# A change to a kernel

A Trainium2 kernel in raw Bass. Each change is traced through the code before it is run; then its result is given, and at the end why.

## The inputs

From the reference program:

~~~python
D_MODEL = 1024
BATCH = 1
SEQ = 256
DEPTH = 2
CHUNK = 64
Q_BLOCK = 128
ROPE_THETA = 500000.0
NORM_EPS = 1e-6
N_MIXERS = 2
DA_HEADS = 8
DA_HEAD_DIM = D_MODEL // (2 * DA_HEADS)
DA_ROT = DA_HEAD_DIM // 4
MLA_HEADS = 16
MLA_Q_RANK = 384
MLA_KV_RANK = 256
MLA_NOPE = 64
MLA_ROPE = 32
MLA_V = 64
FFN_HIDDEN = 2816
CONV_WIDTH = 3
N_DA_LAYERS = (DEPTH + N_MIXERS - 1) // N_MIXERS
N_MLA_LAYERS = DEPTH // N_MIXERS
N_CONV_LAYERS = (DEPTH + N_MIXERS - 1) // N_MIXERS
N_ATTN_LAYERS = DEPTH // N_MIXERS
N_HEADS = 16
N_KV_HEADS = 4
HEAD_DIM = D_MODEL // N_HEADS
GROUP = N_HEADS // N_KV_HEADS
WINDOW = 128
BLOCK = 128
NEG_INF = -1e30
N_BUCKETS = 32
MAX_DISTANCE = 128
PEER_HEADS = 8
N_KEYS = 128
N_EXPERTS = N_KEYS * N_KEYS
PEER_TOPK = 16
QUERY_DIM = 256
SUB_DIM = QUERY_DIM // 2
PEER_CHUNK = 128
RMS_EPS = 1e-6
_drawn_inputs = setup_inputs
def setup_inputs(seed=0):
    out = dict(first_inputs(seed))
    for name, value in second_inputs(seed + 1).items():
        if name != "x":
            out[name + "_2"] = value
    return out
def setup_inputs(seed=0):
    import zlib
    import numpy as np
    out = dict(_drawn_inputs(seed))
    spreads = {}
    factors = {'attn_norm_g': 2.85,
     'ffn_norm_g': 4.421,
     'da_subln_g': 4.836,
     'mla_q_norm_g': 8.0,
     'mla_kv_norm_g': 8.0,
     'ffn_conv_b': 4.578,
     'final_norm_g': 4.127,
     'attn_norm_g_2': 8.0,
     'attn_sink_2': 8.0,
     'rel_bias_2': 8.0,
     'ffn_norm_g_2': 8.0,
     'peer_w_q_2': 3.814,
     'peer_subkeys_2': 3.816,
     'peer_u_2': 4.225,
     'peer_v_2': 3.794,
     'final_norm_g_2': 2.879}
    for name, (base, spread) in spreads.items():
        noise = np.random.default_rng([zlib.crc32(name.encode()), seed]).standard_normal(out[name].shape)
        drawn = base * np.exp(spread * noise) if base else spread * noise
        out[name] = __import__('jax').numpy.asarray(drawn.astype(out[name].dtype))
    for name, factor in factors.items():
        out[name] = (out[name] * factor).astype(out[name].dtype)
    return out
~~~

## The kernel

This version passes the check below. Parts that the changes do not touch are left out, as marked.

~~~python
from contextlib import ExitStack
import numpy as np
import concourse.bass as bass
from concourse import mybir
ALU = mybir.AluOpType
ACT = mybir.ActivationFunctionType
AX = mybir.AxisListType
F32 = mybir.dt.float32
F32R = mybir.dt.float32r
U32 = mybir.dt.uint32
P = 128
T = 256
# ... lines 13 to 80 left out
LEAD = 38
# ... lines 82 to 87 left out
def program(nc, I, consts, hot, laid_columns, laid_rows, out):
    plan = {}
    at = [0, 0]
    def linear(name, blocks, groups):
        plan[name] = (at[0], at[1])
# ... lines 93 to 99 left out
    linear("mla_in", 6, 2)
# ... lines 101 to 111 left out
    linear("gqa_qkv", 12, 3)
# ... lines 113 to 121 left out
    for b in range(2):
        sizes[plan["mla_in"][0] + 4 + b] = 4 * 160
# ... lines 124 to 132 left out
    def v_block(layer, i):
        B = plan[f"peer{layer}"][0] + LEAD
        if i < LEAD - 1:
            return B + i
        return B + 2 * i - LEAD + 2 - (1 if i == P - 1 else 0)
    with ExitStack() as ctx:
# ... lines 139 to 161 left out
        Ah = sb("Ah", [P, 2, T], F32R)
        Al = sb("Al", [P, 2, T], F32R)
# ... lines 164 to 168 left out
        gl = sb("gl", [P, 2, T])
        kept = sb("kept", [P, KEPT - IN_X - 20, T])
        Af = kept[:, 0:2, :]
# ... lines 172 to 196 left out
        def lead_row(layer, j):
# ... lines 198 to 206 left out
            return gl[:, j % 2, :]
# ... lines 208 to 210 left out
        def S(name):
            if name not in sems:
                sems[name] = ctx.enter_context(nc.semaphore(name))
            return sems[name]
        raw_in = [S(f"raw_in{i}") for i in range(RING)]
        hi_made, lo_made, split_used = S("hi_made"), S("lo_made"), S("split_used")
# ... lines 217 to 261 left out
        da.S, da.PT = view(12288, 16, 384), view(18432, 4, 384)
# ... lines 263 to 279 left out
        mla.S, mla.PT = view(17728, 16, 384), view(23872, 8, 384)
# ... lines 281 to 298 left out
        gqa.S, gqa.PT = view(7168, 16, 512), view(23552, 4, 512)
# ... lines 300 to 340 left out
        G = view(0, P, T)
# ... lines 342 to 348 left out
        for name, kcs in (("n0", 8), ("oda", 8), ("n1", 8), ("n2", 8), ("mcq", 3), ("mck", 2), ("omla", 8), ("n3", 8),
# ... lines 350 to 353 left out
        for i, (name, adds, j) in enumerate((("n0", 0, 0), ("n1", 4, 0), ("n2", 8, 1), ("n3", 12, 1), ("f0", 16, 2), ("n4", 20, 2),
                                             ("n5", 24, 3), ("n6", 28, 4), ("n7", 32, 4), ("f1", 36, 5))):
            norms[name] = (i, adds, j)
        halves = {name: 2 * n for n, name in enumerate(("n1", "n2", "n3", "n5", "n6", "n7", "f1"))}
        BEHIND = ("n0", "n2", "n6")
# ... lines 359 to 361 left out
        tcopies = {"da_qkv": 0, "mla_in": 6, "mla_uq": 8, "mla_ukv": 11, "gqa_qkv": 15}
# ... lines 363 to 370 left out
        def _(pe):
# ... lines 372 to 410 left out
            def rows_group(B, G0, per, ncol, k0=0, ex=0, behind=None):
                pair = 2 * (G0 % 2)
                kc, last = k0, k0 + sum(per) - 1
                for b, m in enumerate(per):
                    pe.wait_ge(lo_made, made(B + b) + ex)
# ... lines 416 to 423 left out
                    i.then_inc(split_used, 1)
# ... lines 425 to 427 left out
            def cols_group(B, G0, ex=0):
                pair = 2 * (G0 % 2)
                for b in range(4):
                    pe.wait_ge(lo_made, made(B + b) + ex)
# ... lines 432 to 437 left out
                    i.then_inc(split_used, 1)
                fresh[0] = None
            def paired_group(B, G0, ex=0):
                pair = 2 * (G0 % 2)
                for b in range(4):
                    pe.wait_ge(lo_made, made(B + b) + ex)
# ... lines 444 to 450 left out
                    i.then_inc(split_used, 1)
                fresh[0] = None
            def wide(name, ah, al, kcs, within={}):
# ... lines 454 to 473 left out
                for kc in range(kcs - 2):
# ... lines 475 to 479 left out
                    i.then_inc(split_used, 1)
                if name in ("down0", "down1"):
                    pe.wait_ge(S("act_lo"), 11 * (int(name[-1]) + 1))
                for t in range(TT):
                    for h in range(2):
                        for kc in (kcs - 2, kcs - 1):
# ... lines 486 to 489 left out
                            if t and h:
                                i.then_inc(split_used, 1)
# ... lines 492 to 530 left out
            def attention(a, groups):
# ... lines 532 to 582 left out
                        i = pe.matmul(PS[:, b, t * T:(t + 1) * T], anti,
                                      gqkv[:, t, (GQA_H + GQA_KV) * GQA_DH:(GQA_H + 2 * GQA_KV) * GQA_DH], start=True, stop=True)
                    i.then_inc(aux_full, 1)
                def pairs(s):
                    for j in new_pairs(a, s) if s < a.nsub else ():
                        pair(j)
                def step(s, paired=False):
                    if not paired:
                        pairs(s)
                    if s < a.nsub:
                        scores(s)
                    if 0 <= s - 5 < a.nsub:
                        turn_weights(s - 5)
                    if s == 7:
                        for g in groups:
                            acc_ready(g)
                        if a is gqa:
                            pe.wait_ge(S("v_turned"), 1)
                        if a is da:
                            pe.wait_ge(S("copied_act"), 6)
                            pe.wait_ge(S("copied_dve"), 6)
                    if s >= 7:
                        values(s - 7)
                    elif paired:
                        pairs(s + 1)
                    if a is not da and s >= a.nsub + 5:
                        turn_heads(a, (0,) if s == a.nsub + 5 else (1, 2), bank)
                def rest(first, paired=False):
                    for s in range(first, a.nsub + 7):
                        step(s, paired and s == first)
                    ao = S(f"{nm}_o_read")
                    acc_free[groups[-1]] = acc_free[groups[-1] - 1] = [(ao, 2 * DA_H if a is da else 4)]
                    bank_free[4] = [(ao, 2 * DA_H if a is da else 5)]
# ... lines 616 to 622 stand in the diff
                    n = u_block(layer, i)
                    pe.wait_ge(lo_made, made(n) + ex)
                    if i >= LEAD + 2:
                        pe.wait_ge(h_summed, h0 + i - 1 + exa)
                    elif layer:
                        pe.wait_ge(h_summed, P - LEAD)
                    s = n % RING
                    both = PS[:, 6 + i % 2, :].rearrange("p (c t) -> p c t", c=2)
                    for k in range(KD):
                        if i == LEAD and k % 2 == 0:
                            pe.wait_ge(S("x_low"), 4 * layer + k // 2 + 1)
                        pe.matmul(both, hi[:, s, k * P:(k + 1) * P], xx[:, :, k, :], start=k == 0, stop=False)
                    for k in range(KD):
                        m = pe.matmul(both[:, 0, :], lo[:, s, k * P:(k + 1) * P], xh[:, k, :], start=False, stop=k == KD - 1)
                    m.then_inc(split_used, 1)
# ... lines 638 to 644 stand in the diff
                            ts = slice(t * P, (t + 1) * P)
                            w = slice(h * 512, (h + 1) * 512)
                            m = mm3(PS[:, 2 * ((G0 + h) % 2) + t, :], Ah[:, i % 2, ts], Al[:, i % 2, ts],
                                    hi[:, s, w], lo[:, s, w], i == 0, i == P - 1)
                            if i == P - 1 and not (t and h):
                                m.then_inc(part_summed, 1)
                    m.then_inc(split_used, 1)
                pe.wait_ge(S("lead_gelu"), LEAD * (layer + 1) - 1)
                for i in range(4):
                    values(i)
                for b in range(4, 8):
                    for s, v in bank_free[b]:
                        pe.wait_ge(s, v)
                with pe.Fori(0, (LEAD - 6) // 4, 1) as it:
                    for i in range(4, 8):
                        values(i, it * 4, it * 4)
                values(LEAD - 2)
                for i in (LEAD, LEAD + 1):
                    hidden(i)
                    values(i - 1)
                with pe.Fori(0, (P - LEAD - 2) // 4, 1) as it:
                    for i in range(LEAD + 2, LEAD + 6):
                        hidden(i, it * 8, it * 4)
                        values(i - 1, it * 8, it * 4)
                values(P - 1)
                for h in range(2):
                    acc_free[G0 + h] = [(x_new, xadds[f"peer{layer}"] + 3 + h)]
            def routing(layer):
                wq = f"wq{layer}"
                B, G0 = plan[wq]
                ra, rd = S("rq_act"), S("rq_dve")
                def scores(j):
                    pe.wait_ge(ra, 4 * layer + j + 1)
# ... lines 678 to 694 left out
                def lead(j):
# ... lines 696 to 711 left out
                    if j < THREE:
# ... lines 713 to 720 left out
                        m.then_inc(split_used, 1)
# ... lines 722 to 730 left out
                    m.then_inc(split_used, 1)
# ... lines 732 to 825 left out
            norm("n2")
            rows_linear("mla_in", [([2] * 4, 512, 0), ([4, 4], 160, 0)])
# ... lines 828 to 851 left out
            for layer in range(2):
                if layer:
                    norm("n6")
                    B, G1 = plan["gqa_qkv"]
                    G0 = plan["gqa_wo"][1]
                    step, rest, pairs, turn_v = attention(gqa, (G0, G0 + 1))
                    for g in range(3):
# ... lines 859 to 861 left out
                        acc_free[G1 + g] = [(s, tcopies["gqa_qkv"] + g + 1) for s in tcopy]
# ... lines 863 to 873 left out
        def _(act):
            cp = nc.scalar
            def split(B, size=BLK, ex=0):
                s = B % RING
                act.wait_ge(raw_in[s], landed[B] + 4 * ex)
                if B >= RING:
                    act.wait_ge(split_used, B - RING + 1 + ex)
                cp.activation(hi[:, s, 0:size], raw[:, s, 0:size], ACT.Copy).then_inc(hi_made, 1)
            nxt = [0]
            def splits_to(B):
                while nxt[0] < B:
                    split(nxt[0], sizes.get(nxt[0], BLK))
                    nxt[0] += 1
            def turned(name, gain, first=0, ks=None):
                base, kcs = xt[name]
                for k in range(kcs) if ks is None else ks:
                    if k % 2 == 0:
                        act.wait_ge(aux_full, aux_at[(name, k // 2)])
                        b = aux_bank[(name, k // 2)]
                    sc = 1.0 if gain is None else (pT[:, gain + k:gain + k + 1] if isinstance(gain, int) else gain)
                    cp.activation(xh[:, first + k, :], PS[:, b, (k % 2) * T:(k % 2 + 1) * T], ACT.Copy,
                                  scale=sc).then_inc(xt_hi, 1)
            def norm(name, gain=None):
                i, adds, j = norms[name]
                def scale(t):
                    act.wait_ge(S("rstd_made"), 2 * i + t + 1)
                    cp.activation(XS[:, t, 512:D], X[:, t, 512:D], ACT.Copy, scale=rstd[:, t:t + 1]).then_inc(xs_made, 1)
                def root(t):
                    act.wait_ge(S("half_summed"), halves[name] + t + 1)
                    act.wait_ge(sq_made, 4 * i + 2 * t + 2)
                    cp.activation(ss[:, 6 + t:7 + t], ss[:, 2 * t + 1:2 * t + 2], ACT.Sqrt, bias=eps_half[:, t:t + 1]).then_inc(rt_made, 1)
                whole = name not in ("f0", "f1") + BEHIND
                if not adds:
                    act.wait_ge(S("set_up"), 1)
                cp.activation(small[:, 58:59], ss[:, 4:5], ACT.Sqrt)
                for q, (t, w) in enumerate(quarters):
                    if adds:
                        act.wait_ge(x_new, adds - 3 + q)
                    elif q % 2 == 0:
                        act.wait_ge(S(f"x_in{t}"), 16)
                    cp.activation(XS[:, t, w], X[:, t, w], ACT.Square, scale=0.5 * D ** -0.5,
                                  accum_out=ss[:, q:q + 1]).then_inc(sq_made, 1)
                    if q == (2 if name in ("n6", "f1") else 1):
                        root(0)
                    if q == 2 and whole:
# ... lines 919 to 924 stand in the diff
                if whole:
                    scale(1)
                if gain is not None:
                    turned(name, gain)
            def two_norms(gain):
                i = norms["f0"][0]
                def root_both(t):
                    act.wait_ge(ms_made, 2 * i + 2 * t + 2)
                    cp.activation(rt2[:, t:t + 1], ms2[:, t:t + 1], ACT.Sqrt).then_inc(rt_made, 1)
                def scale(t):
                    act.wait_ge(S("rstd_made"), 2 * i + t + 1)
                    cp.activation(XS[:, t, 512:D], XS[:, t, 512:D], ACT.Copy, scale=rs2[:, t:t + 1]).then_inc(xs_made, 1)
                cp.activation(small[:, 58:59], ss[:, 4:5], ACT.Sqrt)
                for q, (t, w) in enumerate(quarters):
                    act.wait_ge(x_new, norms["f0"][1] - 3 + q)
                    cp.activation(junk[:, t, w], X[:, t, w], ACT.Square, scale=0.5 * D ** -0.5,
                                  accum_out=ss[:, q:q + 1]).then_inc(sq_made, 1)
                    act.wait_ge(S("y_made"), q + 1)
                    cp.activation(junk2[:, t, w], XS[:, t, w], ACT.Square, scale=0.5 * D ** -0.5,
                                  accum_out=sy[:, q:q + 1]).then_inc(sq_made, 1)
                    if q == 1:
                        root_both(0)
                scale(0)
                root_both(1)
                scale(1)
                turned("n4", gain)
                for t in range(TT):
                    cp.activation(ss[:, 6 + t:7 + t], ss[:, 4 + t:5 + t], ACT.Sqrt).then_inc(rt_made, 1)
            def rows_copy(name, g, G0, size, dst, bank_ex=0, ex=0):
                cp.copy(dst(0), PS[:, 2 * (G0 % 2), 0:size]).then_inc(S("copied_act"), 1)
            def attention(a):
                nm = a.name
                w_all = P * len(a.blocks)
# ... lines 958 to 1029 left out
            def after(B):
                act.wait_ge(split_used, B)
# ... lines 1032 to 1055 left out
            def qkv_copy(g, it=0):
                ex = it * 2
                act.wait_ge(split_used, B + 4 * g + 4 + ex * 4)
# ... lines 1059 to 1087 left out
            def ffn(layer, nm, gain):
# ... lines 1089 to 1092 left out
                def conv_a(g, it=0):
                    act.wait_ge(split_used, B + 4 * g + 4 + it * 8)
# ... lines 1095 to 1131 left out
            norm("n2", G_ATTN + KD)
            def rows_linear(name, groups, dst, after=(), normed=None):
# ... lines 1134 to 1140 left out
                def copy(g):
                    act.wait_ge(split_used, ends[g])
# ... lines 1143 to 1156 left out
            copies = tcopies["mla_in"]
# ... lines 1158 to 1168 left out
            rows_linear("mla_in", [([2] * 4, 512, 0), ([4, 4], 160, 0)],
                        lambda t, g: proj[:, t, 0:512] if g == 0 else proj[:, t, 512:672], {0: q_part}, "n2")
# ... lines 1171 to 1179 left out
            for g in range(4):
                act.wait_ge(split_used, B + g + 1)
# ... lines 1182 to 1190 left out
            for g in range(6):
                if g < 5:
                    splits_to(B + 4 * g + 8)
                if g < 2:
                    act.wait_ge(split_used, B + 4 * g + 4)
# ... lines 1196 to 1209 left out
            def routing(layer):
# ... lines 1211 to 1218 left out
                def u_high(j):
                    n = u_block(layer, j)
                    act.wait_ge(raw_in[n % RING], landed[n])
                    if j >= 4:
                        act.wait_ge(split_used, u_block(layer, j - 4) + 1)
                    cp.activation(lead_hi(j), raw[:, n % RING, :], ACT.Copy).then_inc(S("u_high"), 1)
                splits_to(B + 4)
                for g in range(4):
# ... lines 1227 to 1231 left out
                    act.wait_ge(split_used, B + 4 * g + 4)
# ... lines 1233 to 1237 left out
                def lead(j):
                    act.wait_ge(split_used, u_block(layer, j) + 1)
# ... lines 1240 to 1258 left out
                def batch(b):
                    act.wait_ge(aux_full, n0 + b + 1)
                    src = PS[:, 4 + (n0 + b) % 4, :].rearrange("p (t i) -> p t i", t=4)
                    dst = G[:, :, 4 * b:4 * b + 4].rearrange("p i t -> p t i")
# ... lines 1263 to 1281 left out
            def peer(layer, lead):
                B, _ = plan[f"peer{layer}"]
                a0 = layer * P
                M = B + LEAD
                h0 = LEAD * layer
                def gelu(i, exa=0):
                    act.wait_ge(S("h_summed"), (P - LEAD) * layer + i - LEAD + 1 + exa)
                    cp.activation(gl[:, i % 2, :], gl[:, i % 2, :], ACT.Gelu).then_inc(S("gelu_made"), 1)
                def lead_high(i, ex=0):
                    act.wait_ge(S("lead_weighed"), h0 + i + 1 + ex)
                    if i >= 2:
                        act.wait_ge(split_used, v_block(layer, i - 2) + 1 + ex)
                    g = G[:, bass.ds(i + ex, 1), :].rearrange("p a b -> p (a b)")
                    cp.activation(Ah[:, i % 2, :], g, ACT.Copy).then_inc(S("lead_high"), 1)
# ... lines 1296 to 1331 left out
            B, G0 = plan["gqa_qkv"]
            def group_copy(g):
                act.wait_ge(split_used, B + 4 * g + 4)
# ... lines 1335 to 1357 left out
        def _(dve):
# ... lines 1359 to 1370 left out
            def split(B, size=BLK, ex=0):
                s = B % RING
                dve.wait_ge(hi_made, made(B) + ex)
                V.tensor_tensor(lo[:, s, 0:size], raw[:, s, 0:size], hi[:, s, 0:size].bitcast(F32),
                                ALU.subtract).then_inc(lo_made, 1)
# ... lines 1376 to 1384 left out
            def exp_small(x, n, ni, r, p):
                link(V.tensor_scalar(x, x, -87.0, 88.0, ALU.max, ALU.min))
                link(V.tensor_scalar(n, x, 1.0 / float(np.log(2.0)), 12582912.0, ALU.mult, ALU.add))
                link(V.tensor_scalar(n, n, 12582912.0, None, ALU.subtract))
# ... lines 1389 to 1402 left out
            def splits_to(B):
                while nxt[0] < B:
                    split(nxt[0], sizes.get(nxt[0], BLK))
                    nxt[0] += 1
            def turned(name, gain, first=0, ks=None):
                base, kcs = xt[name]
                for k in range(kcs) if ks is None else ks:
# ... lines 1410 to 1413 left out
                    if gain is None:
                        i = V.tensor_tensor(xl[:, first + k, :], src, xhk, ALU.subtract)
                    else:
                        g = pT[:, gain + k:gain + k + 1] if isinstance(gain, int) else gain
                        i = V.scalar_tensor_tensor(xl[:, first + k, :], src, g, xhk, ALU.mult, ALU.subtract)
# ... lines 1419 to 1428 left out
                                    ALU.add).then_inc(ms_made, 1)
            def half_sum(name, t):
                dve.wait_ge(sq_made, 4 * norms[name][0] + 2 * t + 1)
                V.tensor_scalar(eps_half[:, t:t + 1], ss[:, 2 * t:2 * t + 1], EPS / 4, None, ALU.add).then_inc(S("half_summed"), 1)
            def root(name, t):
                i, adds, j = norms[name]
                dve.wait_ge(ms_made, 2 * i + t + 1)
                dve.wait_ge(rt_made, 2 * i + t + 1)
                rsqrt_one(ss[:, 4 + t:5 + t], ss[:, 6 + t:7 + t], rstd[:, t:t + 1], rstd[:, 2 + t:3 + t]).then_inc(S("rstd_made"), 1)
            def scaled(name, t):
                i, adds, j = norms[name]
                dve.wait_ge(S("rstd_made"), 2 * i + t + 1)
                if name == "f1":
                    dve.wait_ge(S("gain_in"), 32)
                    for w in ((slice(0, 512), slice(512, D)) if t else (slice(0, D),)):
                        V.scalar_tensor_tensor(XS[:, t, w], X[:, t, w], rstd[:, t:t + 1], fing[:, w], ALU.mult,
                                               ALU.mult).then_inc(S("final_made"), 1)
                else:
                    V.tensor_scalar(XS[:, t, 0:512], X[:, t, 0:512], rstd[:, t:t + 1], None, ALU.mult).then_inc(xs_made, 1)
            def add_x(name, B_end, then, gain):
                _, G0 = plan[name]
                if "peer" in name:
                    dve.wait_ge(S("x_back"), 16 * (int(name[-1]) + 1))
                for q, (t, w) in enumerate(quarters):
                    if q < 3:
                        dve.wait_ge(part_summed, 3 * list(xadds).index(name) + q + 1)
                    else:
                        mean(then, 0)
                        if "peer" not in name:
                            root(then, 0)
                        dve.wait_ge(split_used, B_end)
                    V.tensor_tensor(X[:, t, w], X[:, t, w], PS[:, 2 * ((G0 + q % 2) % 2) + t, :], ALU.add).then_inc(x_new, 1)
                    if q % 2:
# ... lines 1462 to 1467 stand in the diff
                    root(then, 1)
                    return
                if "peer" in name:
                    root(then, 0)
                scaled(then, 0)
                mean(then, 1)
                root(then, 1)
                scaled(then, 1)
                if gain is not None:
                    turned(then, gain)
            def two_norms(gain):
                i, adds, _ = norms["f0"]
                _, G0 = plan["down1"]
                def add(q):
                    t, w = quarters[q]
                    if q < 3:
                        dve.wait_ge(part_summed, 3 * list(xadds).index("down1") + q + 1)
                    else:
                        dve.wait_ge(split_used, plan["down1"][0] + FT)
                    V.tensor_tensor(X[:, t, w], X[:, t, w], PS[:, 2 * ((G0 + q % 2) % 2) + t, :], ALU.add).then_inc(x_new, 1)
                    dve.wait_ge(x_new, adds - 3 + q)
                    V.tensor_tensor(XS[:, t, w], X[:, t, w], fing[:, w], ALU.mult).then_inc(S("y_made"), 1)
                def means(t):
                    dve.wait_ge(sq_made, 4 * i + 4 * t + 3)
                    V.tensor_scalar(ss[:, 4 + t:5 + t], ss[:, 2 * t:2 * t + 1], ss[:, 2 * t + 1:2 * t + 2], EPS / 4, ALU.add,
                                    ALU.add).then_inc(ms_made, 1)
                    dve.wait_ge(ms_made, 2 * i + 2 * t + 1)
                    link(V.tensor_scalar(tmp2[:, t:t + 1], ss[:, 4 + t:5 + t], EPS, sy[:, 2 * t:2 * t + 1], ALU.mult, ALU.add))
                    dve.wait_ge(sq_made, 4 * i + 4 * t + 4)
                    V.tensor_tensor(ms2[:, t:t + 1], tmp2[:, t:t + 1], sy[:, 2 * t + 1:2 * t + 2], ALU.add).then_inc(ms_made, 1)
                def root_both(t):
                    dve.wait_ge(rt_made, 2 * i + t + 1)
                    rsqrt_one(ms2[:, t:t + 1], rt2[:, t:t + 1], rs2[:, t:t + 1], tmp2[:, t:t + 1]).then_inc(S("rstd_made"), 1)
# ... lines 1501 to 1531 left out
            def rope(x1, x2, cos, sin, t1, t2, o1=None, o2=None):
# ... lines 1533 to 1535 left out
                last([V.tensor_tensor(o1, o1, t2, ALU.subtract), V.tensor_tensor(o2, o2, t1, ALU.add)])
# ... lines 1537 to 1671 left out
            def qkv_copy(g, it=0):
                dve.wait_ge(split_used, B + 4 * g + 4 + it * 8)
# ... lines 1674 to 1682 left out
            def parameters():
# ... lines 1684 to 1691 left out
                link(V.tensor_tensor(neg_lam, lam_sum[:, 1:2], lam_sum[:, 0:1], ALU.subtract))
# ... lines 1693 to 1735 left out
            def ffn(layer):
# ... lines 1737 to 1760 left out
                def lo_out(g, it=0):
                    dve.wait_ge(S("act_hi"), base + g + 1 + it * 2)
                    V.tensor_tensor(actL[:, bass.ds(2 * g + it * 4, 2), :].rearrange("p a b -> p (a b)"), prod[:, g % 2, :],
                                    actH[:, bass.ds(2 * g + it * 4, 2), :].rearrange("p a b -> p (a b)").bitcast(F32),
                                    ALU.subtract).then_inc(S("act_lo"), 1)
# ... lines 1766 to 1792 left out
                wide(f"down{layer}", 22, *(("f0", G_CONV2) if layer else ("n2", G_ATTN + KD)))
            ffn(0)
            def rows_linear(name, groups, dst, after=(), normed=None):
# ... lines 1796 to 1803 left out
                for g in range(len(groups)):
                    if g + 1 < len(groups):
                        one(g + 1)
                    dve.wait_ge(split_used, ends[g])
# ... lines 1808 to 1824 left out
            def q_part():
                dve.wait_ge(S("copied_act"), tcopies["mla_in"] + 1)
                scaled_part(0, 0, MLA_QR)
                splits_to(plan["mla_uq"][0] + 1)
            rows_linear("mla_in", [([2] * 4, 512, 0), ([4, 4], 160, 0)],
                        lambda t, g: proj[:, t, 0:512] if g == 0 else proj[:, t, 512:672], {0: q_part}, "n2")
# ... lines 1831 to 1834 left out
            dve.wait_ge(S("copied_act"), tcopies["mla_in"] + 2)
# ... lines 1836 to 1857 left out
            for g in range(4):
                dve.wait_ge(split_used, B + g + 1)
# ... lines 1860 to 1874 left out
            for g in range(6):
# ... lines 1876 to 1882 left out
                if g in (2, 3):
                    dve.wait_ge(S("mix_read"), 2)
                    dve.wait_ge(split_used, B + 4 * g + 4)
# ... lines 1886 to 1895 left out
                if g >= 4:
                    if g == 5:
                        splits_to(plan["cout"][0] + RING - 1)
                    dve.wait_ge(split_used, B + 4 * g + 4)
# ... lines 1900 to 1906 left out
                    V.tensor_tensor(actL[:, half, :], cvY[:, g - 4], actH[:, half, :].bitcast(F32), ALU.subtract).then_inc(S("mix_lo"), 1)
            wide("cout", 8, "n5", G_FFN2)
            def routing(layer):
# ... lines 1910 to 1927 left out
                for g in range(4):
                    if g < 3:
                        splits_to(B + 4 * g + 8)
                    dve.wait_ge(split_used, B + 4 * g + 4)
# ... lines 1932 to 1950 left out
                V.tensor_tensor(cand2[:, :, :, 0:TOPK], tv, tv[:, :, :, 0:1].to_broadcast([P, TT, PH, TOPK]), ALU.subtract).then_inc(step, 1)
# ... lines 1952 to 1957 left out
                for r, step_p, first in ((ra, TOPK, 0), (rb, CUT, WHOLE * TOPK - WHOLE * CUT)):
                    link(V.tensor_scalar(r, tpf, 1.0 / step_p, -first / step_p - (step_p - 1) / (2.0 * step_p), ALU.mult, ALU.add))
                    link(V.tensor_scalar(r, r, whole, None, ALU.add))
                    link(V.tensor_scalar(r, r, whole, None, ALU.subtract))
# ... lines 1962 to 1965 left out
                V.tensor_tensor(rb, tpf, rows_end[:, 0], ALU.subtract).then_inc(S("places_made"), 1)
# ... lines 1967 to 2000 left out
                def batch(b, ex=0):
                    if b >= HOTS:
                        dve.wait_ge(aux_full, n0 + b - HOTS + 1 + ex)
                    first = oh[:, b % HOTS].rearrange("p c x -> p (c x)")[:, 0:5 * P].rearrange("p (t i) -> p t i", t=5)
                    chosen = (firsts[:, bass.ds(b + ex, 1), :].rearrange("p b t -> p (b t)").unsqueeze(2)
                              .to_broadcast([P, 5, P]))
                    V.tensor_tensor(first, iota5, chosen, ALU.is_equal).then_inc(hot, 1)
                    for k in range(3):
                        t = 4 * b + k + 4 * ex
# ... lines 2010 to 2016 left out
            def peer(layer):
                B, _ = plan[f"peer{layer}"]
                M = B + LEAD
                dve.wait_ge(S("dense_read"), 64 * (layer + 1))
                def weigh_lead(i):
                    dve.wait_ge(S("lead_gelu"), LEAD * layer + i + 1)
                    V.tensor_tensor(G[:, i, :], G[:, i, :], lead_row(layer, i), ALU.mult).then_inc(S("lead_weighed"), 1)
                def x_low(n):
                    w = slice(2 * n, 2 * n + 2)
                    V.tensor_tensor(xl[:, w, :], xw[:, w, :], xh[:, w, :].bitcast(F32),
                                    ALU.subtract).then_inc(S("x_low"), 1)
                def lead_low(i):
                    dve.wait_ge(S("lead_high"), LEAD * layer + i + 1)
                    if i < 2:
                        dve.wait_ge(S("lead_weighed"), LEAD * layer + 4)
                    else:
                        dve.wait_ge(split_used, v_block(layer, i - 2) + 1)
                    V.tensor_tensor(Al[:, i % 2, :], G[:, i, :], Ah[:, i % 2, :].bitcast(F32), ALU.subtract).then_inc(S("a_made"), 1)
                for i in range(8):
                    weigh_lead(i)
                lead_low(0)
                lead_low(1)
                for p in range(3):
                    for i in range(4 * p + 8, 4 * p + 12):
                        weigh_lead(i)
                    split(M + p)
                for p in range(3, LEAD + 3):
                    if 4 <= p < LEAD + 2:
                        lead_low(p - 2)
                    if p + 17 < LEAD:
                        weigh_lead(p + 17)
                    elif p + 13 < LEAD:
                        x_low(p + 17 - LEAD)
# ... lines 2050 to 2056 stand in the diff
                with dve.Fori(0, (P - LEAD - 2) // 2, 1) as it:
                    for x in range(2):
                        add_parts(LEAD + x, it * 2)
                        split(M + p0 + 2 * x, BLK, it * 4)
                        split(M + p0 + 2 * x + 1, BLK, it * 4)
# ... lines 2062 to 2067 stand in the diff
                add_x(f"peer{layer}", B + 2 * P, *(("f1", None) if layer else ("n6", G_ATTN2)))
            routing(0)
            peer(0)
            clear_keys(gqa)
            B, G0 = plan["gqa_qkv"]
            copies = tcopies["gqa_qkv"]
            rows = S("gqa_rows_ready")
            def group_copy(g):
                dve.wait_ge(split_used, B + 4 * g + 4)
                dve.wait_ge(S("rstd_made"), 2 * norms["n6"][0] + 2)
                V.tensor_scalar(gqkv[:, 1, qkv_cols[g]:qkv_cols[g] + 512], PS[:, 2 * ((G0 + g) % 2) + 1, :], rstd[:, 1:2], None,
                                ALU.mult).then_inc(S("copied_dve"), 1)
            def both_copied(g):
                dve.wait_ge(S("copied_act"), copies + g + 1)
                dve.wait_ge(S("copied_dve"), copies + g + 1)
            one, rest = attention(gqa)
            splits_to(B + 8)
            group_copy(0)
            both_copied(0)
            last([V.tensor_copy(kdup[:, t], gqkv[:, t, D:D + GQA_KV * GQA_DH].rearrange("p (g d) -> p g d", d=GQA_DH)
                                .unsqueeze(2).to_broadcast([P, GQA_KV, 2, GQA_DH])) for t in range(TT)])
            V.tensor_copy(small[:, 5:6], neg_lam).then_inc(rows, 1)
            splits_to(B + 12)
            group_copy(1)
            both_copied(1)
            V.tensor_copy(small[:, 5:6], neg_lam).then_inc(rows, 1)
            for s in range(3):
                one(s)
            group_copy(2)
            both_copied(2)
            V.tensor_copy(small[:, 5:6], neg_lam).then_inc(rows, 1)
            rest(3)
            wide("gqa_wo", 8, "n7", G_FFN2 + KD)
# ... lines 2101 to 2103 left out
        def _(pool):
# ... lines 2105 to 2120 left out
            for layer in range(2):
                if layer:
                    attention(gqa)
                a0 = layer * P
                pool.wait_ge(split_used, plan[f"wq{layer}"][0] + 4)
# ... lines 2126 to 2129 left out
                def u_low(j):
                    n = u_block(layer, j)
                    pool.wait_ge(S("u_high"), THREE * layer + j + 1)
                    last = u_block(layer, 0)
                    pool.wait_ge(split_used, u_block(layer, j - 4) + 1 if j >= 4 else last - (last - j - 1) % RING)
                    nc.gpsimd.tensor_tensor(lo[:, j % RING, :], raw[:, n % RING, :], lead_hi(j).bitcast(F32),
                                            ALU.subtract).then_inc(S("u_low"), 1)
                for j in range(THREE_FIRST):
                    u_low(j)
                pool.wait_ge(S("cands_made"), layer + 1)
                for j in range(THREE_FIRST, THREE):
                    u_low(j)
                pool.wait_ge(S("places_made"), layer + 1)
                st = seltmp[1]
                for m in range(DVE_KEYS, TOPK):
                    nc.gpsimd.tensor_scalar(st[:, :, :, m], tijf[:, 1].rearrange("p t h k -> p (t h) k"), float(m), 1.0,
                                            ALU.is_equal, ALU.mult).then_inc(S("keys_compared"), 1)
                pool.wait_ge(S("keys_compared"), (TOPK - DVE_KEYS) * (layer + 1))
                keys = sif.rearrange("p t (h c) k -> p (t h) c k", c=2)[:, :, 1, DVE_KEYS:]
                nc.gpsimd.tensor_tensor(st[:, :, :, DVE_KEYS:], st[:, :, :, DVE_KEYS:],
                                        keys.unsqueeze(2).to_broadcast([P, TT * PH, TOPK, TOPK - DVE_KEYS]),
                                        ALU.mult).then_inc(S("keys_picked"), 1)
                def weigh(i, ex=0):
                    pool.wait_ge(S("gelu_made"), (P - LEAD) * layer + i - LEAD + 1 + ex)
                    pool.wait_ge(split_used, v_block(layer, i - 2) + 1 + 2 * ex)
                    s = i % 2
                    g = G[:, bass.ds(i + ex, 1), :].rearrange("p a b -> p (a b)")
                    nc.gpsimd.tensor_tensor(Af[:, s, :], gl[:, s, :], g, ALU.mult).then_inc(S("a_raw"), 1)
                    nc.gpsimd.tensor_tensor(Ah[:, s, :], gl[:, s, :], g, ALU.mult).then_inc(S("a_raw"), 1)
                    pool.wait_ge(S("a_raw"), 2 * ((P - LEAD) * layer + i - LEAD) + 2 + 2 * ex)
                    nc.gpsimd.tensor_tensor(Al[:, s, :], Af[:, s, :], Ah[:, s, :].bitcast(F32), ALU.subtract).then_inc(S("a_made"), 1)
                weigh(LEAD)
# ... lines 2162 to 2168 stand in the diff
                sp.dma_start(X[:, t, :], I["x"][0][t * P:(t + 1) * P, :]).then_inc(S(f"x_in{t}"), 16)
                if t == 0:
                    sp.dma_start(con[:, 0:P], consts[:, 0:P]).then_inc(S("ident_in"), 16)
            sp.dma_start(pT[:, 0:KD], laid_columns[:, 0:KD]).then_inc(S("first_gain_in"), 16)
            def load(dst, src):
                sp.dma_start(dst, src).then_inc(params_in, 16)
            def parameters():
                sp.dma_start(pT[:, KD:], laid_columns[:, KD:]).then_inc(S("columns_in"), 16)
                load(con[:, P:], consts[:, P:])
                load(lamv, laid_rows[:, 0:4 * DA_DH].rearrange("o (k d) -> o k d", d=DA_DH).to_broadcast([P, 4, DA_DH]))
                load(sinks, laid_rows[:, 4 * DA_DH:].to_broadcast([P, GQA_H]))
                load(subg, I["da_subln_g"].rearrange("l (p o) -> p (l o)", o=1))
                load(hotv[0:BUCKETS + 1, :], hot[:, 0:512])
                load(relv[0:BUCKETS, :], I["rel_bias_2"])
                load(relv[BUCKETS:BUCKETS + 1, :], hot[BUCKETS:BUCKETS + 1, 512:])
            def block_in(B, src, ex=0, shape=None):
                s = B % RING
                if B >= RING:
                    if B - RING in lead_lows:
                        sp.wait_ge(S("u_low"), lead_lows[B - RING])
                    elif B - RING in leads:
                        sp.wait_ge(split_used, B - RING + 1)
                    else:
                        sp.wait_ge(lo_made, made(B - RING) + ex)
                n = 1
                for d in src.shape[1:]:
                    n *= d
                dst = raw[:, s, 0:n]
                if len(src.shape) == 3:
                    dst = dst.rearrange("p (a b) -> p a b", a=src.shape[1])
                elif len(src.shape) == 4:
                    dst = dst.rearrange("p (a b c) -> p a b c", a=src.shape[1], b=src.shape[2])
                sp.dma_start(dst, src).then_inc(raw_in[s], 16)
# ... lines 2202 to 2207 left out
            def ffn(layer):
# ... lines 2209 to 2211 left out
                def group(it):
                    for b in range(4):
                        s = (B + b) % RING
                        sp.wait_ge(lo_made, made(B + b - RING) + it * 4)
# ... lines 2216 to 2218 left out
                        sp.dma_start(dst, src).then_inc(raw_in[s], 16)
                with sp.Fori(0, 11, 1) as it:
# ... lines 2221 to 2235 left out
            B = plan["mla_in"][0]
# ... lines 2237 to 2251 left out
            sp.wait_ge(split_used, plan["up1"][0] + 44)
            sp.dma_start(fing, I["final_norm_g"].unsqueeze(0).to_broadcast([P, D])).then_inc(S("gain_in"), 16)
            even("cin", I["conv_w_in_2"][0], 6, (2, 3, 4, 5, 0, 1))
            wide("cout", I["conv_w_out_2"][0], KD)
            def peer(layer):
                B = plan[f"peer{layer}"][0]
                u, v = I["peer_u_2"][layer], I["peer_v_2"][layer]
                def u_in(i, ex=0, exb=0):
                    block_in(u_block(layer, i), u[bass.ds(i * P + ex * P, P), :], exb)
                def v_in(i, ex=0, exb=0):
                    block_in(v_block(layer, i), v[bass.ds(i * P + ex * P, P), :], exb)
                for i in range(LEAD):
                    u_in(i)
                    if i == 0:
                        sp.wait_ge(xs_made, 4 * norms["n7" if layer else "n5"][2] + 4)
                        sp.dma_start(aside, X[:, :, :]).then_inc(S("x_aside"), 16)
                for i in range(4):
                    v_in(i)
                with sp.Fori(0, (LEAD - 6) // 4, 1) as it:
                    for i in range(4, 8):
                        v_in(i, it * 4, it * 4)
                v_in(LEAD - 2)
                sp.wait_ge(S("lead_weighed"), LEAD * layer + KEPT)
                sp.wait_ge(S("x_aside"), 16 * (layer + 1))
                sp.dma_start(X[:, :, :], aside).then_inc(S("x_back"), 16)
                with sp.Fori(0, (P - LEAD) // 2, 1) as it:
                    for i in (LEAD, LEAD + 1):
                        u_in(i, it * 2, it * 4)
                        v_in(i - 1, it * 2, it * 4)
                v_in(P - 1)
            even("wq0", I["peer_w_q_2"][0], 4)
            peer(0)
            even("gqa_qkv", I["attn_w_qkv_2"][0], 3, (2, 0, 1))
            sp.wait_ge(split_used, plan["gqa_qkv"][0] + 4)
            sp.wait_ge(S("table_out"), 16)
            for n in range(1, 4):
                bias_heads(sp, n)
# ... lines 2289 to 2295 stand in the diff
        "da_subln_g", "da_w_o", "mla_w_in", "mla_q_norm_g", "mla_kv_norm_g", "mla_w_uq", "mla_w_ukv", "mla_w_o",
        "ffn_w_up", "ffn_conv_w", "ffn_conv_b", "ffn_w_down", "final_norm_g", "conv_norm_g_2", "conv_w_in_2",
        "conv_w_2", "conv_w_out_2", "attn_norm_g_2", "attn_w_qkv_2", "attn_sink_2", "attn_w_o_2", "rel_bias_2",
        "ffn_norm_g_2", "peer_w_q_2", "peer_subkeys_2", "peer_u_2", "peer_v_2", "final_norm_g_2"]
_COLUMNS = ["attn_norm_g", "ffn_norm_g", "mla_q_norm_g", "mla_kv_norm_g", "conv_norm_g_2", "attn_norm_g_2", "ffn_norm_g_2",
            "conv_w_2", "ffn_conv_w", "ffn_conv_b"]
_ROWS = ["da_lam_q1", "da_lam_q2", "da_lam_k1", "da_lam_k2", "attn_sink_2"]
def kernel(**inputs):
    import concourse.bacc as bacc
    from concourse.bass_utils import run_bass_kernel_spmd
    nc = bacc.Bacc("TRN2", target_bir_lowering=False, num_devices=1, dynamic_dma_scratch_size=1024)
    arrays, I = {}, {}
    for name in _INS:
        if name in _COLUMNS or name in _ROWS:
            continue
        a = np.asarray(inputs[name])
        if name == "peer_u_2":
            a = a.reshape(2, P, P, KD, P).transpose(0, 1, 4, 3, 2).reshape(2, P * P, D)
        if name == "peer_subkeys_2":
            a = a.reshape(2, 2 * PH, P, P).transpose(0, 3, 1, 2)
        a = np.ascontiguousarray(a)
        arrays["in_" + name] = a
        I[name] = nc.dram_tensor("in_" + name, a.shape, mybir.dt.from_np(a.dtype), kind="ExternalInput").ap()
    columns = [np.asarray(inputs[name]).reshape(-1, P) for name in _COLUMNS[:-2]]
    for l in range(2):
        columns += [np.asarray(inputs[name])[l].reshape(-1, P) for name in _COLUMNS[-2:]]
    rows = [np.asarray(inputs[name]).reshape(1, -1) for name in _ROWS]
    laid = []
    for name, a in (("laid_columns", np.concatenate(columns).T), ("laid_rows", np.concatenate(rows, axis=1))):
        arrays[name] = np.ascontiguousarray(a)
        laid.append(nc.dram_tensor(name, a.shape, F32, kind="ExternalInput").ap())
    packed, hot = shape_constants()
    arrays["shape_constants"], arrays["bucket_rows"] = packed, hot
# ... lines 2329 to 2334 left out
~~~

## The check

Each version is built for the chip and then run in the instruction-level simulator with its race detector on. The run must end, and the outputs must be finite and agree with the reference within bounds. A version can fail by a data race, a semaphore race, a deadlock, NaN or inf, wrong values, a read of memory that it has not written, or a refusal by the build. The simulator fills memory that was never written with NaN and refuses most reads of bytes that still belong to an earlier tile.

## Change 1, to the kernel above

~~~diff
--- before.py
+++ after.py
@@ -616,7 +616,7 @@
                 return step, rest, pairs, turn_v
             def peer(layer):
                 B, G0 = plan[f"peer{layer}"]
-                a0 = layer * P
+                a0 = layer * (P - 1)
                 h_summed, a_made = S("h_summed"), S("a_made")
                 h0 = (P - LEAD) * layer - LEAD
                 def hidden(i, ex=0, exa=0):
@@ -638,7 +638,10 @@
                 def values(i, ex=0, exa=0):
                     n = v_block(layer, i)
                     pe.wait_ge(lo_made, made(n) + ex)
-                    pe.wait_ge(a_made, a0 + i + 1 + exa)
+                    if i < P - 1:
+                        pe.wait_ge(a_made, a0 + i + 1 + exa)
+                    else:
+                        pe.wait_ge(S("a_last"), layer + 1)
                     s = n % RING
                     for t in range(TT):
                         for h in range(2):
@@ -919,6 +922,7 @@
                         scale(0)
                 if name in BEHIND:
                     turned(name, gain)
+                    splits_to(plan["mla_in" if name == "n2" else "gqa_qkv"][0] + 4)
                     root(1)
                     return
                 root(1)
@@ -1462,6 +1466,7 @@
                         half_sum(then, t)
                 if then in BEHIND:
                     turned(then, gain)
+                    splits_to(B_end + 4)
                     mean(then, 1)
                     if "peer" in name:
                         root(then, 0)
@@ -2050,7 +2055,7 @@
                     split(M + p)
                 def add_parts(i, ex=0):
                     dve.wait_ge(split_used, u_block(layer, i) + 1 + 2 * ex)
-                    dve.wait_ge(S("a_made"), P * layer + i - 1 + ex)
+                    dve.wait_ge(S("a_made"), (P - 1) * layer + i - 1 + ex)
                     V.tensor_reduce(gl[:, i % 2, :], PS[:, 6 + i % 2, :].rearrange("p (c t) -> p t c", c=2), AX.X,
                                     ALU.add).then_inc(S("h_summed"), 1)
                 p0 = LEAD + 3
@@ -2062,6 +2067,15 @@
                 add_parts(P - 2)
                 split(B + 2 * P - 1)
                 add_parts(P - 1)
+                last_row = (P - LEAD) * (layer + 1)
+                s = (P - 1) % 2
+                dve.wait_ge(S("gelu_made"), last_row)
+                dve.wait_ge(split_used, v_block(layer, P - 3) + 1)
+                dve.wait_ge(S("a_raw"), 2 * last_row - 2)
+                V.tensor_tensor(Af[:, s, :], gl[:, s, :], G[:, P - 1, :], ALU.mult).then_inc(S("a_raw"), 1)
+                V.tensor_tensor(Ah[:, s, :], gl[:, s, :], G[:, P - 1, :], ALU.mult).then_inc(S("a_raw"), 1)
+                dve.wait_ge(S("a_raw"), 2 * last_row)
+                V.tensor_tensor(Al[:, s, :], Af[:, s, :], Ah[:, s, :].bitcast(F32), ALU.subtract).then_inc(S("a_last"), 1)
                 nxt[0] = B + 2 * P
                 if layer == 0:
                     splits_to(B + 2 * P + 2)
@@ -2162,7 +2176,6 @@
                 with pool.Fori(0, (P - LEAD - 2) // 2, 1) as it:
                     for i in (LEAD + 1, LEAD + 2):
                         weigh(i, it * 2)
-                weigh(P - 1)
         @block.sync
         def _(sp):
             for t in range(TT):
@@ -2289,7 +2302,7 @@
             wide("gqa_wo", I["attn_w_o_2"][0], KD)
             even("wq1", I["peer_w_q_2"][1], 4)
             peer(1)
-            sp.wait_ge(S("a_made"), 2 * P)
+            sp.wait_ge(S("a_last"), 2)
             sp.dma_start(fing, I["final_norm_g_2"].unsqueeze(0).to_broadcast([P, D])).then_inc(S("gain_in"), 16)
             sp.wait_ge(S("gain_in"), 32)
 _INS = ["x", "attn_norm_g", "ffn_norm_g", "da_w_qkv", "da_lam_q1", "da_lam_k1", "da_lam_q2", "da_lam_k2",
~~~

### Trace

1. The hunks in order.
 - Tensor queue, `peer`: `a0` becomes `layer * (P - 1)`.
 - `values`: row 127 waits on the new semaphore `a_last`; other rows keep `a_made`.
 - Activation `norm`: in the `BEHIND` branch, `splits_to(... + 4)` before `root(1)`; touches `hi`, `hi_made`.
 - Vector `add_x`: in that branch, `splits_to(B_end + 4)` before `mean(then, 1)`; touches `lo`, `lo_made`.
 - `add_parts`: the `a_made` base becomes `(P - 1) * layer`.
 - Vector `peer`: three new `tensor_tensor` for row 127 on `Af`, `Ah`, `Al`, `gl`, `G`; `a_raw`, `a_last`.
 - Pool: `weigh(P - 1)` removed.
 - Sync: the second `fing` load waits `a_last >= 2`.

2. Count of `a_made`. `lead_low` gives 38 (LEAD). Pool gives `weigh(LEAD)` = 1, and its loop runs (128-38-2)//2 = 44 trips of two, rows 39 to 126, so 88. The sum is 127 per layer, which is P - 1. The Tensor wait for row 0 of layer 1 is 127 + 1 = 128, its first new increment. Row 126 of layer 1 waits 254, the last one.

3. Rows reached by `values`. The loop runs 22 trips over i = 40..43, with `values(i - 1, it * 8, it * 4)`: rows 39 to 42 first, 123 to 126 last. The test `i < P - 1` sees only 39..42 there, so it takes `a_made`. Only `values(P - 1)` takes `a_last`, waiting 1 in layer 0 and 2 in layer 1. Vector increments it once per layer, and the second increment lies far behind the first wait. Closed.

4. `add_parts(i)` waits `127 * layer + i - 1`. For i = 127 that is 126 of the layer, so `weigh(125)` has finished reading `gl[:, 1]` before it is refilled. The count exists without row 127. Closed.

5. Count of `a_raw`. Pool adds 2 per row, 89 rows, 178 per layer. In layer 0 `last_row` = 90, and Vector waits 2*90 - 2 = 178, adds 2 and waits 180. In layer 1 Pool's first wait is 2*90 + 2 = 182, which is 180 plus its own two. Vector there waits 358 = 180 + 178, then 360. Can increments from two engines meet one wait? Pool's largest wait in layer 0 is 178, and Vector adds only after 178 is reached. Pool's first increment in layer 1 follows `gelu_made` 91, which follows `h_summed` 91, issued by Vector long after its wait for 180. The order is total.

6. Slot reuse for row 127, s = 1. The last user was row 125: Pool wrote `Af[:, 1]`, `Ah[:, 1]`, `Al[:, 1]`, and Tensor read the last two. `dve.wait_ge(split_used, v_block(layer, P - 3) + 1)`: `v_block(125)` is offset 38 + 250 - 38 + 2 = 252, so the count is 253. Tensor's `values(125)` itself waited for `a_made`, so Pool's `Al` subtraction had ended. Row 126 uses slot 0 and may still be running without conflict.

7. Inputs of the new instructions. `gl[:, 1]` is made in place by Activation's gelu, and `gelu_made >= 90 * (layer + 1)` is the completion of row 127. `G[:, P - 1, :]` is [128, 256] like `gl[:, s, :]`; Vector already reads and writes `G[:, i, :]` in `weigh_lead`, after `dense_read`. All operands lie in SBUF over 128 partitions from the same quadrant. Between the second product and the subtraction stands `dve.wait_ge(S("a_raw"), 2 * last_row)`, the semaphore that the Trainium skill's page on VectorE asks for in a read after write on one engine. The third write carries `a_last`, and Tensor reads after it.

8. Does Vector's new stop close a circle? Gelu of row 127 needs `h_summed` 90, given by `add_parts(P - 1)` just before. `values(125)` and Pool's row 126 need nothing later from Vector: every `lo` block through B + 255 is split before the stop. If Activation splits the next blocks first, their raw slots need only `lo_made` of a block RING earlier, already made. No circle in the printed lines. Activation's order in 1296 to 1331 is left out.

9. The choice in `norm`: `"mla_in" if name == "n2" else "gqa_qkv"`. `BEHIND` also holds "n0". Would n0 force Activation to split through hundreds of blocks and hang? `norm` handles `if not adds`, which only n0 matches, so the suspicion is serious. But `norm` calls `root(0)` for every name, and `root` indexes `halves[name]`; `halves` lists n1, n2, n3, n5, n6, n7 and f1 only. A call with "n0" would raise a KeyError in the version that passes. So n0 does not go through this function, and the n0 branches in it are dead. Only n2 and n6 reach the new line.

10. The early splits for n2 and n6. The quarter loop has waited all four `x_new`; the fourth add follows `dve.wait_ge(split_used, B_end)`. So every earlier block is consumed, and block B_end + 3 asks `split_used >= B_end + 4 - RING`, met for RING of at least 4. `hot` order on the sync queue: the first four blocks of the next linear need only `lo_made` of older blocks. The extra wait `sp.wait_ge(split_used, plan["gqa_qkv"][0] + 4)` comes after all of `gqa_qkv` is queued. Correction of a name: `hot` above plays no part; the sync queue's program order is meant.

11. Vector and Activation against each other there. Vector's splits wait `hi_made`, which Activation gives after `turned`, whose high halves Vector's own `turned` already awaited. Activation's `root(1)` waits `half_summed`, issued by Vector before its `turned`, and its own squares. Vector's `root(then, 0)` and `root(then, 1)` wait `rt_made` later. No cycle. For peer0, `nxt[0] = B + 2 * P` was set, 2 blocks are split, and B_end + 4 adds two. Sizes: `mla_in` blocks 0 to 3 are full; only 4 and 5 are short, and both engines use `sizes`. Starting Tensor earlier is safe for n6: `group_copy` waits `rstd_made` for both halves. The matching wait for `mla_in` is left out.

12. Removed `weigh(P - 1)`: its waits went to Vector. Pool's move into `attention(gqa)` is earlier; its first waits (2105 to 2120) are left out. The leftover `a0 = layer * P` in Activation and Pool is used by no printed line.

13. The `fing` load. `a_made >= 2P` used to cover every `weigh`. `a_last >= 2` covers all reads of `G` and `gl` (through `a_raw` 358), but not Pool's last `Al` subtraction of row 126, which reads `Af[:, 0]` and `Ah[:, 0]`. Does `fing` share bytes with `kept[:, 0]`? Its allocation is left out. If it lies in the arena under `G`, the wait suffices; if it lay on `Af`, nothing would order it. The printed lines show no such overlap.

14. Weighing: all counts close, and the riskiest new accesses are Vector's writes to slot 1, ordered by `dve.wait_ge(split_used, v_block(layer, P - 3) + 1)` and the `a_raw` wait. The open point is where `fing` lies, a possible data race only. No fault follows from the printed lines, so a pass is expected.

Verdict before the run: it passes the check (chance of passing: 77 in 100).

### Result

The version passed the check. It also gave the right result on a Trainium2 chip.

## Why change 1 passed

A near version failed with a semaphore race:

~~~text
SemaphoreRace: DVE (I-14824) increments semaphore 161:a_made from 127 to 128 and is not ordered after PE (I-6160)'s wait for it >= 127, which can be met by Pool (I-16452) (incremented it to 127) and also by this update: on hardware the wait may pass after either.
~~~

From that version to this one:

~~~diff
--- before.py
+++ after.py
@@ -617,5 +617,5 @@
             def peer(layer):
                 B, G0 = plan[f"peer{layer}"]
-                a0 = layer * P
+                a0 = layer * (P - 1)
                 h_summed, a_made = S("h_summed"), S("a_made")
                 h0 = (P - LEAD) * layer - LEAD
@@ -639,5 +639,8 @@
                     n = v_block(layer, i)
                     pe.wait_ge(lo_made, made(n) + ex)
-                    pe.wait_ge(a_made, a0 + i + 1 + exa)
+                    if i < P - 1:
+                        pe.wait_ge(a_made, a0 + i + 1 + exa)
+                    else:
+                        pe.wait_ge(S("a_last"), layer + 1)
                     s = n % RING
                     for t in range(TT):
@@ -2053,5 +2056,5 @@
                 def add_parts(i, ex=0):
                     dve.wait_ge(split_used, u_block(layer, i) + 1 + 2 * ex)
-                    dve.wait_ge(S("a_made"), P * layer + i - 1 + ex)
+                    dve.wait_ge(S("a_made"), (P - 1) * layer + i - 1 + ex)
                     V.tensor_reduce(gl[:, i % 2, :], PS[:, 6 + i % 2, :].rearrange("p (c t) -> p t c", c=2), AX.X,
                                     ALU.add).then_inc(S("h_summed"), 1)
@@ -2073,5 +2076,5 @@
                 V.tensor_tensor(Ah[:, s, :], gl[:, s, :], G[:, P - 1, :], ALU.mult).then_inc(S("a_raw"), 1)
                 dve.wait_ge(S("a_raw"), 2 * last_row)
-                V.tensor_tensor(Al[:, s, :], Af[:, s, :], Ah[:, s, :].bitcast(F32), ALU.subtract).then_inc(S("a_made"), 1)
+                V.tensor_tensor(Al[:, s, :], Af[:, s, :], Ah[:, s, :].bitcast(F32), ALU.subtract).then_inc(S("a_last"), 1)
                 nxt[0] = B + 2 * P
                 if layer == 0:
@@ -2300,5 +2303,5 @@
             even("wq1", I["peer_w_q_2"][1], 4)
             peer(1)
-            sp.wait_ge(S("a_made"), 2 * P)
+            sp.wait_ge(S("a_last"), 2)
             sp.dma_start(fing, I["final_norm_g_2"].unsqueeze(0).to_broadcast([P, D])).then_inc(S("gain_in"), 16)
             sp.wait_ge(S("gain_in"), 32)
~~~

The riskiest move is giving row 127's two products and its subtraction to Vector while Pool still makes rows 38 to 126. In layer 0 `a_made` now ends at 38 + 1 + 88 = 127, all from Activation-paced `lead_low` on Vector and then from Pool. The last part is signalled by `.then_inc(S("a_last"), 1)`, and `values(P - 1)` waits `S("a_last"), layer + 1`.

The near version put that increment on `a_made`. Its message names the pair: Vector's step from 127 to 128 against Tensor's wait for 127, which Pool's increment to 127 should meet. Vector's nearest waits order its instruction after `a_made` 126 and Tensor's `hidden(P - 1)` (the waits in `add_parts(P - 1)`), row 125's use (`split_used` for `v_block(layer, P - 3)`), row 127's gelu, `a_raw` 178 and its own two products. None of these includes Pool's final `Al` subtraction for row 126. So Vector could count first, and Tensor's wait for row 126 (0 + 126 + 1 = 127) could pass with that subtraction unfinished. The rule, from the message: an increment that can meet a wait meant for another must be ordered after that wait, or after the increments that the wait counts.

With `a_last`, only Vector increments it, once a layer. The other differing lines follow from 127 counts a layer: `a0 = layer * (P - 1)`, the `add_parts` base, and the `fing` wait on `a_last` 2.

The trace in hindsight. The forecast was right. Steps 2 and 3 decided it: 127 counts of `a_made` a layer, and row 127 alone on `a_last`. Step 5 rightly tested two engines on `a_raw`; the passing run agrees.

Step 11 is inexact in "Vector's `root(then, 0)` and `root(then, 1)` wait `rt_made` later": for n2, which follows `down0`, `add_x` calls `root(then, 0)` inside its quarter loop, before `turned` and the new splits. Activation's `root(0)` for n2 also comes before its new splits, so the step's finding of no cycle stands.

Step 8 rested on the omitted Activation lines, step 10 on "RING of at least 4", step 11 on the omitted `mla_in` wait, step 12 on omitted Pool waits, step 13 on the omitted placing of `fing`. The simulator's pass settles these doubts for its race detector; the chip run showed only a right result.

To carry over. When one of a series of semaphore increments moves to another engine, check that it is ordered after every wait meant for the earlier increments or, as on `a_raw` here, after the increments that meet those waits; if it is not, give it its own semaphore and recount every wait on the old one.
